# Rescheduling the PEER top-k steps so that they span a tile's lookahead and its own expert loop

A Trainium2 kernel in raw Bass, reviewed for correctness before it was run.

## The reference

~~~python
import math
import jax, jax.numpy as jnp
from jax import lax
import numpy as np
D_MODEL = 1024
BATCH = 1
SEQ = 512
DEPTH = 1
CONV_CH = 512
CONV_K = 3
N_HEADS = 8
HEAD_DIM = 64
N_KV = 2
HPG = N_HEADS // N_KV
ATTN_W = N_HEADS * HEAD_DIM
KV_W = N_KV * HEAD_DIM
MIX_W = CONV_CH + ATTN_W
CMP_BLOCK = 32
CMP_STRIDE = 16
CMP_HIDDEN = 256
SEL_BLOCK = 64
SEL_TOP = 16
WINDOW = 512
Q_BLOCK = 64
N_GATES = 3 * N_HEADS
PEER_HEADS = 8
PEER_NKEYS = 128
PEER_EXPERTS = PEER_NKEYS * PEER_NKEYS
PEER_DKEY = 256
PEER_TOPK = 16
PEER_CHUNK = 128
EPS = 1e-6
NEG_INF = -1e30
FORCE = 1e4
COL_SIZES = [CONV_CH, CONV_CH, CONV_CH, ATTN_W, KV_W, KV_W, KV_W, KV_W, KV_W, KV_W, N_GATES]
IN_COLS = sum(COL_SIZES)
SPLIT_POINTS = list(np.cumsum(COL_SIZES)[:-1])
kernel_name = "hybrid_conv_nsa_peer_layer"
def rms_norm(x, g):
    x32 = x.astype(jnp.float32)
    y = x32 * lax.rsqrt(jnp.mean(x32 * x32, axis=-1, keepdims=True) + EPS)
    return (y * g.astype(jnp.float32)).astype(x.dtype)
def masked_softmax(s, valid):
    s = jnp.where(valid, s.astype(jnp.float32), NEG_INF)
    return jax.nn.softmax(s, axis=-1)
def short_conv(z, w):
    c = z.shape[-1]
    return lax.conv_general_dilated(
        z, w[:, None, :].astype(z.dtype), window_strides=(1,),
        padding=[(CONV_K - 1, 0)], dimension_numbers=("NWC", "WIO", "NWC"),
        feature_group_count=c)
def compress_blocks(k, pos, w1, w2):
    b, s = k.shape[0], k.shape[1]
    n_cmp = (s - CMP_BLOCK) // CMP_STRIDE + 1
    idx = (jnp.arange(n_cmp) * CMP_STRIDE)[:, None] + jnp.arange(CMP_BLOCK)[None, :]
    blocks = k[:, idx] + pos[None, None, :, None, :]
    flat = blocks.transpose(0, 1, 3, 2, 4).reshape(b, n_cmp, N_KV, CMP_BLOCK * HEAD_DIM)
    return jax.nn.gelu(flat @ w1) @ w2
def nsa(q, kc, vc, ks, vs, kw, vw, gates):
    b, s = q.shape[0], q.shape[1]
    dt = q.dtype
    n_cmp = kc.shape[1]
    n_sel = s // SEL_BLOCK
    n_top = min(SEL_TOP, n_sel)
    scale = HEAD_DIM ** -0.5
    cmp_start = jnp.arange(n_cmp) * CMP_STRIDE
    cmp_end = cmp_start + CMP_BLOCK - 1
    sel_start = jnp.arange(n_sel) * SEL_BLOCK
    overlap = ((cmp_start[:, None] < sel_start[None, :] + SEL_BLOCK)
               & (cmp_start[:, None] + CMP_BLOCK > sel_start[None, :])).astype(jnp.float32)
    ks_blk = ks.reshape(b, n_sel, SEL_BLOCK, N_KV, HEAD_DIM).transpose(0, 3, 1, 2, 4)
    vs_blk = vs.reshape(b, n_sel, SEL_BLOCK, N_KV, HEAD_DIM).transpose(0, 3, 1, 2, 4)
    kw_pad = jnp.pad(kw, ((0, 0), (WINDOW, 0), (0, 0), (0, 0)))
    vw_pad = jnp.pad(vw, ((0, 0), (WINDOW, 0), (0, 0), (0, 0)))
    gather_blocks = jax.vmap(jax.vmap(lambda kb, ix: kb[ix]))
    j = jnp.arange(n_sel)
    def block(i):
        t0 = i * Q_BLOCK
        tq = t0 + jnp.arange(Q_BLOCK)
        qb = lax.dynamic_slice_in_dim(q, t0, Q_BLOCK, axis=1).reshape(b, Q_BLOCK, N_KV, HPG, HEAD_DIM)
        s_c = jnp.einsum('bqghd,bngd->bghqn', qb, kc).astype(jnp.float32) * scale
        valid_c = cmp_end[None, :] <= tq[:, None]
        has_c = jnp.any(valid_c, axis=-1).astype(jnp.float32)[:, None]
        p_c = masked_softmax(s_c, valid_c) * has_c
        o_c = jnp.einsum('bghqn,bngd->bqghd', p_c.astype(dt), vc)
        imp = jnp.einsum('bghqn,nj->bgqj', p_c, overlap)
        qblk = tq // SEL_BLOCK
        forced = (j[None, :] == 0) | (j[None, :] == qblk[:, None]) | (j[None, :] == qblk[:, None] - 1)
        imp = jnp.where(j[None, :] > qblk[:, None], -FORCE, imp + jnp.where(forced, FORCE, 0.0))
        _, sel = lax.top_k(imp, n_top)
        k_sel = gather_blocks(ks_blk, sel)
        v_sel = gather_blocks(vs_blk, sel).reshape(b, N_KV, Q_BLOCK, n_top * SEL_BLOCK, HEAD_DIM)
        kpos = sel[..., None] * SEL_BLOCK + jnp.arange(SEL_BLOCK)
        valid_s = (kpos <= tq[None, None, :, None, None]).reshape(b, N_KV, Q_BLOCK, n_top * SEL_BLOCK)
        s_s = jnp.einsum('bqghd,bgqnkd->bghqnk', qb, k_sel).reshape(
            b, N_KV, HPG, Q_BLOCK, n_top * SEL_BLOCK).astype(jnp.float32) * scale
        p_s = masked_softmax(s_s, valid_s[:, :, None])
        o_s = jnp.einsum('bghqm,bgqmd->bqghd', p_s.astype(dt), v_sel)
        kwb = lax.dynamic_slice_in_dim(kw_pad, t0, WINDOW + Q_BLOCK, axis=1)
        vwb = lax.dynamic_slice_in_dim(vw_pad, t0, WINDOW + Q_BLOCK, axis=1)
        tk = t0 - WINDOW + jnp.arange(WINDOW + Q_BLOCK)
        valid_w = (tk[None, :] <= tq[:, None]) & (tk[None, :] > tq[:, None] - WINDOW) & (tk[None, :] >= 0)
        s_w = jnp.einsum('bqghd,bkgd->bghqk', qb, kwb).astype(jnp.float32) * scale
        p_w = masked_softmax(s_w, valid_w)
        o_w = jnp.einsum('bghqk,bkgd->bqghd', p_w.astype(dt), vwb)
        g = lax.dynamic_slice_in_dim(gates, t0, Q_BLOCK, axis=1).reshape(b, Q_BLOCK, N_KV, HPG, 3).astype(dt)
        o = g[..., 0:1] * o_c + g[..., 1:2] * o_s + g[..., 2:3] * o_w
        return o.reshape(b, Q_BLOCK, ATTN_W)
    out = lax.map(block, jnp.arange(s // Q_BLOCK))
    return out.transpose(1, 0, 2, 3).reshape(b, s, ATTN_W)
def peer(xn, wq, subkeys, u, v):
    b, s, d = xn.shape
    t = b * s
    xt = xn.reshape(t, d)
    q = (xt @ wq).reshape(t, PEER_HEADS, 2, PEER_DKEY // 2)
    sc = jnp.einsum('thcd,hcnd->thcn', q, subkeys).astype(jnp.float32)
    sv, si = lax.top_k(sc, PEER_TOPK)
    cand = (sv[:, :, 0, :, None] + sv[:, :, 1, None, :]).reshape(t, PEER_HEADS, PEER_TOPK * PEER_TOPK)
    best, bi = lax.top_k(cand, PEER_TOPK)
    i1 = jnp.take_along_axis(si[:, :, 0], bi // PEER_TOPK, axis=-1)
    i2 = jnp.take_along_axis(si[:, :, 1], bi % PEER_TOPK, axis=-1)
    eidx = (i1 * PEER_NKEYS + i2).reshape(t, PEER_HEADS * PEER_TOPK)
    gate = jax.nn.softmax(best, axis=-1).reshape(t, PEER_HEADS * PEER_TOPK).astype(xn.dtype)
    n_c = t // PEER_CHUNK
    def chunk(args):
        xc, ec, gc = args
        h = jnp.einsum('td,tkd->tk', xc, u[ec])
        a = gc * jax.nn.gelu(h)
        return jnp.einsum('tk,tkd->td', a, v[ec])
    out = lax.map(chunk, (xt.reshape(n_c, PEER_CHUNK, d),
                          eidx.reshape(n_c, PEER_CHUNK, PEER_HEADS * PEER_TOPK),
                          gate.reshape(n_c, PEER_CHUNK, PEER_HEADS * PEER_TOPK)))
    return out.reshape(b, s, d)
def setup_inputs(seed: int = 0) -> dict:
    key = jax.random.key(seed)
    ks = jax.random.split(key, 20)
    f32 = jnp.float32
    nrm = lambda k, shape, sc: jax.random.normal(k, shape, f32) * sc
    L = DEPTH
    return {
        "x": nrm(ks[0], (BATCH, SEQ, D_MODEL), 1.0),
        "ln1": 1.0 + nrm(ks[1], (L, D_MODEL), 0.02),
        "w_in": nrm(ks[2], (L, D_MODEL, IN_COLS), D_MODEL ** -0.5),
        "conv_w": nrm(ks[3], (L, CONV_K, CONV_CH), CONV_K ** -0.5),
        "cmp_pos_k": nrm(ks[4], (L, CMP_BLOCK, HEAD_DIM), 0.1),
        "cmp_pos_v": nrm(ks[5], (L, CMP_BLOCK, HEAD_DIM), 0.1),
        "cmp_k_w1": nrm(ks[6], (L, CMP_BLOCK * HEAD_DIM, CMP_HIDDEN), (CMP_BLOCK * HEAD_DIM) ** -0.5),
        "cmp_k_w2": nrm(ks[7], (L, CMP_HIDDEN, HEAD_DIM), CMP_HIDDEN ** -0.5),
        "cmp_v_w1": nrm(ks[8], (L, CMP_BLOCK * HEAD_DIM, CMP_HIDDEN), (CMP_BLOCK * HEAD_DIM) ** -0.5),
        "cmp_v_w2": nrm(ks[9], (L, CMP_HIDDEN, HEAD_DIM), CMP_HIDDEN ** -0.5),
        "gn_conv": 1.0 + nrm(ks[10], (L, CONV_CH), 0.02),
        "gn_attn": 1.0 + nrm(ks[11], (L, ATTN_W), 0.02),
        "w_out": nrm(ks[12], (L, MIX_W, D_MODEL), MIX_W ** -0.5),
        "ln2": 1.0 + nrm(ks[13], (L, D_MODEL), 0.02),
        "peer_wq": nrm(ks[14], (L, D_MODEL, PEER_HEADS * PEER_DKEY), D_MODEL ** -0.5),
        "peer_subkeys": nrm(ks[15], (L, PEER_HEADS, 2, PEER_NKEYS, PEER_DKEY // 2), (PEER_DKEY // 2) ** -0.5),
        "peer_u": nrm(ks[16], (L, PEER_EXPERTS, D_MODEL), D_MODEL ** -0.5),
        "peer_v": nrm(ks[17], (L, PEER_EXPERTS, D_MODEL), 0.5),
        "ln_f": 1.0 + nrm(ks[18], (D_MODEL,), 0.02),
    }
def reference(x, ln1, w_in, conv_w, cmp_pos_k, cmp_pos_v, cmp_k_w1, cmp_k_w2, cmp_v_w1, cmp_v_w2,
              gn_conv, gn_attn, w_out, ln2, peer_wq, peer_subkeys, peer_u, peer_v, ln_f):
    b, s, _ = x.shape
    h = x
    for l in range(DEPTH):
        xn = rms_norm(h, ln1[l])
        proj = xn @ w_in[l]
        c_h, c_b, c_c, q, kc, vc, ksl, vsl, kwn, vwn, g = jnp.split(proj, SPLIT_POINTS, axis=-1)
        conv_out = c_b * short_conv(c_c * c_h, conv_w[l])
        r = lambda t: t.reshape(b, s, N_KV, HEAD_DIM)
        kc_c = compress_blocks(r(kc), cmp_pos_k[l], cmp_k_w1[l], cmp_k_w2[l])
        vc_c = compress_blocks(r(vc), cmp_pos_v[l], cmp_v_w1[l], cmp_v_w2[l])
        gates = jax.nn.sigmoid(g.astype(jnp.float32)).reshape(b, s, N_HEADS, 3)
        attn_out = nsa(q.reshape(b, s, N_HEADS, HEAD_DIM), kc_c, vc_c, r(ksl), r(vsl), r(kwn), r(vwn), gates)
        mix = jnp.concatenate([rms_norm(conv_out, gn_conv[l]), rms_norm(attn_out, gn_attn[l])], axis=-1)
        h = h + mix @ w_out[l]
        h = h + peer(rms_norm(h, ln2[l]), peer_wq[l], peer_subkeys[l], peer_u[l], peer_v[l])
    return rms_norm(h, ln_f)
_drawn_inputs = setup_inputs
def setup_inputs(seed=0):
    import zlib
    import numpy as np
    out = dict(_drawn_inputs(seed))
    spreads = {}
    factors = {'cmp_pos_k': 2.694, 'ln_f': 2.903}
    for name, (base, spread) in spreads.items():
        noise = np.random.default_rng([zlib.crc32(name.encode()), seed]).standard_normal(out[name].shape)
        drawn = base * np.exp(spread * noise) if base else spread * noise
        out[name] = __import__('jax').numpy.asarray(drawn.astype(out[name].dtype))
    for name, factor in factors.items():
        out[name] = (out[name] * factor).astype(out[name].dtype)
    return out
~~~

## The kernel before

This version passed the check below.

Parts that the change does not touch are left out, as marked.

~~~python
from contextlib import ExitStack
import numpy as np
import concourse.bass as bass
from concourse import mybir
F32 = mybir.dt.float32
F32R = mybir.dt.float32r
U32 = mybir.dt.uint32
ALU = mybir.AluOpType
ACT = mybir.ActivationFunctionType
AX_X = mybir.AxisListType.X
P = 128
SEQ, D = 512, 1024
TILES = SEQ // P
DC = D // P
HEADS, GROUPS, HD = 8, 2, 64
HPG = HEADS // GROUPS
NB = 32
NCMP = (SEQ - 32) // 16 + 1
NBLK = GROUPS * NCMP
LPAIRS = 16
CC = 4
PH = 8
HC = 2 * PH
TOPK = 16
KTOT = PH * TOPK
EPS = 1e-6
NEG = -1e30
GELU_C = float(np.sqrt(2.0 / np.pi))
RING = 8
GRP = 4
GPE = 3
ITERS = KTOT // RING
SLOTS = 4
STREAM1 = (["kc", "vc", "ks", "kw", "q0", "q1", "q2", "q3", "v0", "v1"]
           + ["h0", "c0", "b0"] + [f"w1k{i}" for i in range(4)] + [f"w1v{i}" for i in range(4)]
           + [f"{s}{c}" for c in range(1, CC) for s in "hcb"])
N1 = len(STREAM1)
NSP = 3
SPLIT = [n for n, name in enumerate(STREAM1) if name[:2] != "w1"]
BRANCH_HEADS = [(b, h) for b in range(2) for h in (0, 4, 1, 5, 2, 6, 3, 7)]
NBH = len(BRANCH_HEADS)
GAPS = 2 * ITERS - 1
def front_plan(cmp=0):
    plan = [{"pe": [], "act": [], "dve": []} for _ in range(GAPS)]
    def put(gap, engine, *step):
        plan[gap][engine].append(step)
    put(cmp, "pe", "cmp_scores")
    put(cmp + 1, "dve", "cmp_shift")
    put(cmp + 1, "act", "cmp_exp")
    put(cmp + 1, "pe", "cmp_turn")
    put(cmp + 2, "dve", "cmp_coef")
    put(cmp + 2, "act", "cmp_turned")
    put(cmp + 2, "pe", "cmp_values")
    put(cmp + 3, "dve", "cmp_out")
    pairs = NBH // 2
    for gap in range(3, 3 + pairs + 2):
        two = lambda pair: (2 * pair, 2 * pair + 1) if 0 <= pair < pairs else ()
        for n in two(gap - 4):
            put(gap, "dve", "max", n)
        for n in two(gap - 5):
            put(gap, "act", "turned", n)
            put(gap, "pe", "values", n)
        for n in two(gap - 4):
            put(gap, "act", "exp", n)
            put(gap, "pe", "turn", n)
        for n in two(gap - 3):
            put(gap, "pe", "scores", n)
    put(5 + pairs // 2, "dve", "branch", 0)
    put(12, "pe", "yc", 0)
    put(12, "pe", "yc", 1)
    put(13, "dve", "branch", 1)
    put(13, "dve", "att_norm")
    put(13, "pe", "att_turn")
    put(13, "dve", "add_yc", 0)
    put(13, "dve", "add_yc", 1)
    put(14, "dve", "att_turned")
    put(14, "pe", "ya", 0)
    put(14, "pe", "ya", 1)
    put(15, "dve", "norm2")
    put(15, "pe", "x2_turn")
    put(16, "act", "x2_turned")
    put(16, "dve", "x2_scale")
    for h in range(PH):
        put(17 + h, "act", "pq_out", h)
        put(17 + h, "pe", "ps", h)
        put(18 + h, "act", "ps_out", h)
    for h in range(PH):
        put(16 + h, "pe", "pq", h)
    for n in range(3 * PH):
        gap, h = 19 + n // 2, n // 3
        put(gap, "dve", ("keys", "cand", "place")[n % 3], h)
        if n % 3 == 1:
            put(gap, "act", "best_exp", h)
        if n % 3 == 0 and h:
            put(gap, "dve", "gates", h - 1)
    put(GAPS - 1, "dve", "gates", PH - 1)
    return plan
def conv_plan(plan):
    for k in range(4, 3 * CC):
        plan[k - 1]["act"].insert(0, ("split", CONV0 + k))
        plan[k - 1]["dve"].append(("split", CONV0 + k))
    for c in range(1, CC):
        for k in range(3):
            plan[3 * c + k]["pe"].insert(0, ("conv", 3 * c + k))
        plan[3 * c + 1]["act"].append(("conv_in", c))
        plan[3 * c + 2]["dve"].append(("conv_mix", c))
        plan[3 * c + 3]["dve"].append(("conv_gate", c))
        plan[3 * c + 3]["act"].append(("conv_out", c))
    last = 3 * CC
    plan[last]["pe"].insert(plan[last]["pe"].index(("yc", 0)), ("conv_squares",))
    plan[last + 1]["dve"].insert(0, ("conv_rstd",))
def schedule():
    plan = front_plan()
    engines = ("pe", "act", "dve")
    first = front_plan(4)
    conv_plan(first)
    ahead = [{e: [(0, s) for s in gap[e]] for e in engines} for gap in first[:START]]
    done = [("place", 0), ("gates", 0)]
    ahead.append({"pe": [], "act": [], "dve": [(0, s) for s in done]})
    inside = [[{e: [] for e in engines} for _ in range(GAPS)] for _ in range(TILES)]
    for gap in range(START, GAPS):
        for e in engines:
            inside[0][gap - START][e] += [(0, s) for s in plan[gap][e] if s not in done]
    for t in range(TILES - 1):
        for gap in range(GAPS):
            for e in engines:
                inside[t][gap][e] += [(t + 1, s) for s in plan[gap][e]]
    for t in range(1, TILES):
        inside[t][1]["dve"].append((t - 1, ("final_norm",)))
    return ahead, inside
CONV0 = 10
START = 20
AHEAD, INSIDE = schedule()
def wide_order():
    names = ["kc", "vc", "ks", "kw", "q0", "q1", "q2", "q3", "va", "vb", "gt", "hidk", "hidv", "kcc", "vcc"]
    for gap in AHEAD + [gap for tile in INSIDE for gap in tile]:
        for t, step in gap["pe"]:
            if step[0] == "cmp_scores":
                names += [("sc", t, 0), ("sc", t, 1)]
            elif step[0] == "cmp_values":
                names += [("oc", t)]
            elif step[0] == "conv_squares":
                names += ["ssq"]
            elif step[0] in ("scores", "yc", "ya", "pq", "ps"):
                names += [(step[0], t, step[1])]
    return {name: n for n, name in enumerate(names)}
def turn_order():
    names = [("x", t, i) for t in range(TILES) for i in range(2)]
    names += ["hid"]
    for gap in AHEAD + [gap for tile in INSIDE for gap in tile]:
        for t, step in gap["pe"]:
            if step[0] == "cmp_turn":
                names += [("pc", t)]
            elif step[0] == "turn":
                names += [("p", t, step[1])]
            elif step[0] == "att_turn":
                names += [("at", t)]
            elif step[0] == "x2_turn":
                names += [("x2", t, 0), ("x2", t, 1)]
    return {name: n for n, name in enumerate(names)}
def layer(nc, A, out):
    WIDE, TURN = wide_order(), turn_order()
    with ExitStack() as ctx:
        where = {}
        def sb(name, shape, dt=F32):
            where[name] = -(-nc.sbuf_base // 32) * 32
            return ctx.enter_context(nc.sbuf_tensor(name, shape, dt))
        def over(name, shape, host, at=0):
            return nc.alloc_sbuf_tensor_at(name, shape, F32R, offset=where[host] + 4 * at)
        def sem(name):
            return ctx.enter_context(nc.semaphore(name))
        wide = ctx.enter_context(nc.psum_tensor("wide", [P, 2, 512], F32))
        turn = ctx.enter_context(nc.psum_tensor("turn", [P, 2, 512], F32))
        att_ps = ctx.enter_context(nc.psum_tensor("att_ps", [P, 2, 512], F32))
        acc = ctx.enter_context(nc.psum_tensor("acc", [P, 2, 512], F32))
        ring = sb("ring", [P, RING, 2 * D])
        w_out = sb("w_out_sb", [P, DC, D])
        xh = sb("xh", [P, 2, D])
        xn2 = sb("xn2", [P, 2, D])
        keys_s = sb("keys_s", [P, PH, 2, P])
        stream = sb("stream", [P, SLOTS, D])
        subk = sb("subk", [P, HC, P])
        qT = sb("qT", [P, HPG, SEQ])
        kT = sb("kT", [P, 2, SEQ])
        vtok = sb("vtok", [P, TILES, 2, P])
        convT = sb("convT", [P, CC, SEQ])
        ln2 = sb("ln2_sb", [P, D])
        lnf = sb("lnf", [P, D])
        ident = sb("ident", [P, P])
        causal = sb("causal", [P, P])
        cmask = sb("cmask", [P, TILES, NB])
        has_c = sb("has_c", [P, 1])
        iota16 = sb("iota16", [P, TOPK])
        iota16i = sb("iota16i", [P, TOPK], mybir.dt.int32)
        mean_col = sb("mean_col", [P, 1])
        convw = sb("convw", [P, CC, 3])
        gnc = sb("gnc", [P, CC])
        gna = sb("gna", [P, CC])
        pos = sb("pos", [P, 2, LPAIRS])
        sig = sb("sig", [P, TILES, 3, HEADS])
        kcc = sb("kcc", [P, NB])
        vbd = sb("vbd", [P, GROUPS, HPG, HD])
        stat = sb("stat", [P, 8])
        newton = sb("newton", [P, 3, TILES])
        rstd_c = sb("rstd_c", [P, TILES])
        rstd_2 = sb("rstd_2", [P, 2])
        mean_x = sb("mean_x", [P, TILES])
        rstd_x = sb("rstd_x", [P, TILES])
        probs = sb("probs", [P, 2, 512])
        probsT = sb("probsT", [P, 2, 512])
        attn = sb("attn", [P, 512])
        atmp = sb("atmp", [P, 512])
        attT = sb("attT", [P, 512])
        xT2 = probs[:, :, :].rearrange("p a b -> p (a b)")
        pq = probsT
        pcs = sb("pcs", [P, GROUPS, HPG, NB])
        pcT = sb("pcT", [P, GROUPS, P])
        cmax = sb("cmax", [P, HEADS])
        csum = sb("csum", [P, HEADS])
        nmax = sb("nmax", [P, NBH])
        sums = sb("sums", [P, 2, HEADS])
        coef = sb("coef", [P, HEADS])
        cand = sb("cand", [P, TOPK, TOPK])
        onehot = atmp[:, :].rearrange("p (c k j) -> p c k j", c=2, k=TOPK)
        sv = sb("sv", [P, 2, TOPK])
        si = sb("si", [P, 2, TOPK], U32)
        sif = sb("sif", [P, 2, TOPK])
        best = sb("best", [P, TOPK])
        bi = sb("bi", [P, TOPK], U32)
        bhl = sb("bhl", [P, 2, TOPK], U32)
        bhlf = sb("bhlf", [P, 2, TOPK])
        ij = sb("ij", [P, 2, TOPK])
        bdiff = sb("bdiff", [P, TOPK])
        bexp = sb("bexp", [P, 2, TOPK])
        bsum = sb("bsum", [P, 2])
        brec = sb("brec", [P, 1])
        idx = sb("idx", [P, TILES, KTOT], U32)
        gate = sb("gate", [P, TILES * KTOT])
        ph = sb("ph", [P, 2, GRP])
        pt1 = sb("pt1", [P, GRP])
        pt2 = sb("pt2", [P, GRP])
        pt3 = sb("pt3", [P, GRP])
        pth = sb("pth", [P, 2, GRP])
        pa = sb("pa", [P, 2, GRP])
        diag = sb("diag", [P, GPE, P])
        flat = ring[:, :, :].rearrange("p a b -> p (a b)")
        xs = flat[:, 0:4096].rearrange("p (t d) -> p t d", t=TILES)
        xw = [flat[:, 4096 + t * D:4096 + (t + 1) * D] for t in range(3)] + [probsT[:, :, :].rearrange("p a b -> p (a b)")]
        sq_x = probs[:, :, :].rearrange("p a b -> p (a b)")
        xn = [over("xn_hi", [P, DC, SEQ], "ring", 8192), over("xn_lo", [P, DC, SEQ], "w_out_sb", CC * D)]
        w_parts = [[over(f"w_{part}{k}", [P, D], host, i * D) for i, part in enumerate(("hi", "lo"))]
                   for k, host in enumerate(("keys_s", "xh", "xn2"))]
        wg = flat[:, 7808:8000]
        wg_parts = [over("wg_hi", [P, DC, 24], "ring", 8000), over("wg_lo", [P, DC, 24], "ring", 4128)]
        ln1 = convT[:, 0:2, :].rearrange("p a s -> p (a s)")
        kvc = flat[:, 12288:13312].rearrange("p (a s) -> p a s", a=2)
        kv2 = flat[:, 13312:15360].rearrange("p (a g s) -> p a g s", a=2, g=GROUPS)
        kvb = flat[:, 5120:7104].rearrange("p (a m n) -> p a m n", a=2, m=LPAIRS)
        w2k = flat[:, 7424:7680].rearrange("p (h n) -> p h n", h=2)
        w2v = flat[:, 7680:7808].rearrange("p (h n) -> p h n", h=2)
        hx = flat[:, 3088:3600].rearrange("p (a h) -> p a h", a=2)
        ht = flat[:, 3600:4112].rearrange("p (a h) -> p a h", a=2)
        hidk = flat[:, 15616:15744].rearrange("p (h g n) -> p h g n", h=2, g=GROUPS)
        hidv = flat[:, 15744:16256].rearrange("p (h g j n) -> p h g j n", h=2, g=GROUPS, j=HPG)
        zc = flat[:, 0:1040].rearrange("p (a s) -> p a s", a=2)
        chs = flat[:, 1040:2064].rearrange("p (a s) -> p a s", a=2)
        cacc = flat[:, 2064:3088].rearrange("p (a s) -> p a s", a=2)
        sqc = flat[:, 3088:4112].rearrange("p (a s) -> p a s", a=2)
        sqsum = flat[:, 4112:4624]
        cout = flat[:, 6144:7168].rearrange("p (a s) -> p a s", a=2)
        params = sem("params")
        ln1_in = sem("ln1_in")
        x_in = [sem(f"x_in{t}") for t in range(TILES)]
        xh_in = [sem(f"xh_in{i}") for i in range(2)]
        w_out_in = [sem(f"w_out_in{i}") for i in range(2)]
        streamed = [sem(f"streamed{i}") for i in range(SLOTS)]
        stream_used = sem("stream_used")
        consts = sem("consts")
        wide_full = [sem(f"wide_full{i}") for i in range(2)]
        wide_free = [sem(f"wide_free{i}") for i in range(2)]
        turn_full = [sem(f"turn_full{i}") for i in range(2)]
        turn_free = [sem(f"turn_free{i}") for i in range(2)]
        vorder = sem("vorder")
        x_squared = sem("x_squared")
        rstd_ready = sem("rstd_ready")
        xw_ready = sem("xw_ready")
        xs_ready = [sem(f"xs_ready{i}") for i in range(2)]
        xn_hi = sem("xn_hi")
        w_hi = sem("w_hi")
        w_lo = sem("w_lo")
        w_parts_used = sem("w_parts_used")
        wg_hi = sem("wg_hi")
        wg_lo = sem("wg_lo")
        kvb_ready = sem("kvb_ready")
        kv2_in = sem("kv2_in")
        hid_poly = sem("hid_poly")
        hid_tanh = sem("hid_tanh")
        hid_out = sem("hid_out")
        conv_ready = sem("conv_ready")
        sq_added = sem("sq_added")
        conv_full = [sem(f"conv_full{i}") for i in range(2)]
        conv_free = [sem(f"conv_free{i}") for i in range(2)]
        cmp_shifted = sem("cmp_shifted")
        cmp_exp = sem("cmp_exp")
        max_ready = sem("max_ready")
        pv_done = sem("pv_done")
        att_free = sem("att_free")
        attn_ready = sem("attn_ready")
        keys_used = sem("keys_used")
        bdiff_ready = sem("bdiff_ready")
        bexp_ready = sem("bexp_ready")
        idx_ready = sem("idx_ready")
        xn2_ready = sem("xn2_ready")
        x2_scaled = sem("x2_scaled")
        landed = [sem(f"landed{i}") for i in range(RING)]
        h_ready = sem("h_ready")
        gelu_step = sem("gelu_step")
        tanh_ready = sem("tanh_ready")
        diag_ready = sem("diag_ready")
        combined = sem("combined")
        vcombined = sem("vcombined")
        acc_read = sem("acc_read")
        out_ready = sem("out_ready")
        out_done = sem("out_done")
        N_PARAMS = 10
        def wait_full(eng, full, use):
            eng.wait_ge(full[use % 2], use // 2 + 1)
        def wait_read(eng, free, use):
            eng.wait_ge(free[use % 2], use // 2 + 1)
        def wait_free(eng, free, use):
            if use >= 2:
                eng.wait_ge(free[use % 2], use // 2)
# ... lines 333 to 382 left out
        def _(pool):
# ... lines 384 to 398 left out
            for c in range(CC):
                pool.wait_ge(conv_ready, 2 * c + 1)
                if c == 0:
                    nc.gpsimd.tensor_copy(sqsum, sqc[:, 0, :]).then_inc(sq_added, 1)
                else:
                    pool.wait_ge(sq_added, c)
                    nc.gpsimd.tensor_tensor(sqsum, sqsum, sqc[:, c % 2, :], ALU.add).then_inc(sq_added, 1)
            for t in range(TILES):
                for k in range(KTOT):
                    n = t * KTOT + k
                    if k % TOPK == 0:
                        pool.wait_ge(idx_ready, t * PH + k // TOPK + 1)
                    if n >= RING:
                        group, j = n // GRP - 2, n % GRP
                        if j < GPE:
                            pool.wait_ge(combined, GPE * group + j + 1)
                        else:
                            pool.wait_ge(vcombined, group + 1)
                    nc.gpsimd.indirect_dma_start(
# ... lines 418 to 420 left out
        CONSTS = 14
        @block.scalar
        def _(act):
# ... lines 424 to 504 left out
            def probs_exp(t, n):
# ... lines 506 to 511 left out
                elif t >= 1:
                    wait_full(act, wide_full, WIDE[("pq", t - 1, PH - 1)])
                nc.scalar.activation(probs[:, n % 2, 0:keys], wide[:, use % 2, 0:keys], ACT.Exp,
                                     bias=nmax[:, n:n + 1], accum_out=sums[:, b, h:h + 1]).then_inc(wide_free[use % 2], 1)
# ... lines 516 to 523 left out
            def step(t, name, i=0):
# ... lines 525 to 550 left out
                elif name == "ps_out":
                    if t >= 1:
                        act.wait_ge(keys_used, PH * (t - 1) + i + 1)
                    if i == 0:
                        act.wait_ge(x2_scaled, t + 1)
                    evac(("ps", t, i), keys_s[:, i, :, :].rearrange("p c n -> p (c n)"), scale=rstd_2[:, t % 2:t % 2 + 1],
                         cols=2 * P)
                elif name == "best_exp":
                    act.wait_ge(bdiff_ready, t * PH + i + 1)
                    nc.scalar.activation(bexp[:, i % 2, :], bdiff[:], ACT.Exp,
                                         accum_out=bsum[:, i % 2:i % 2 + 1]).then_inc(bexp_ready, 1)
            def group(i, q, first=False):
                act.wait_ge(gelu_step, 10 * i + 5 * q + 3)
                nc.scalar.activation(pth[:, q, :], pt3[:], ACT.Tanh, scale=GELU_C).then_inc(tanh_ready, 1)
                act.wait_ge(gelu_step, 10 * i + 5 * q + 5)
                for j in range(GPE):
                    if not first:
                        act.wait_ge(combined, 2 * GPE * i + GPE * q + j + 1 - GPE)
                    nc.scalar.activation(diag[:, j, :], ident[:], ACT.Copy,
# ... lines 570 to 572 left out
        def _(pe):
            held = [None, 1]
            parts = ((0, 0), (0, 1), (1, 0))
            def piece(n):
                pe.wait_ge(streamed[n % SLOTS], 16 * (n // SLOTS + 1))
                return stream[:, n % SLOTS, :]
            def let_go(ins):
                if held[0]:
                    ins.then_inc(held[0], held[1])
                held[:] = None, 1
            def split_piece(name, chunks=DC):
                m = SPLIT.index(STREAM1.index(name))
                pe.wait_ge(w_lo, m + 1)
                return [z[:].rearrange("p (c n) -> p c n", c=chunks) for z in w_parts[m % NSP]]
            def transposes(name, srcs, rows=P):
                use = TURN[name]
# ... lines 589 to 599 left out
            def channels(name, banks, full, free, use):
                w = split_piece(name)
                wait_free(pe, free, use)
                for c in range(DC):
                    for a, b in parts:
                        ins = nc.tensor.matmul(banks[:, use % 2, :], w[a][:, c, :], xn[b][:, c, :],
                                               start=(c == 0 and (a, b) == parts[0]),
                                               stop=(c == DC - 1 and (a, b) == parts[-1]))
                        let_go(ins)
                ins.then_inc(full[use % 2], 1)
                held[0] = w_parts_used
            def tokens(out, t, w):
                for c in range(DC):
                    for a, b in parts:
                        ins = nc.tensor.matmul(out, xn[b][:, c, t * P:(t + 1) * P], w[c][a],
                                               start=(c == 0 and (a, b) == parts[0]),
                                               stop=(c == DC - 1 and (a, b) == parts[-1]))
                        let_go(ins)
                return ins
            for name in ("kc", "vc", "ks", "kw", "q0", "q1", "q2", "q3"):
                channels(name, wide, wide_full, wide_free, WIDE[name])
            halves = [split_piece(name, CC) for name in ("v0", "v1")]
            w = [[z[:, c % CC, :] for z in halves[c // CC]] for c in range(DC)]
            for name, first in (("va", 0), ("vb", 2)):
                use = WIDE[name]
                wait_free(pe, wide_free, use)
                for k in range(2):
                    ins = tokens(wide[:, use % 2, k * 256:(k + 1) * 256], first + k, w)
                ins.then_inc(wide_full[use % 2], 1)
            held[0], held[1] = w_parts_used, 2
# ... lines 630 to 635 left out
            def hidden(a):
# ... lines 637 to 640 left out
                for m in range(LPAIRS):
# ... lines 642 to 645 left out
                    let_go(ins)
                    held[0] = stream_used if m % 4 == 3 else None
                ins.then_inc(wide_full[use % 2], 1)
            hidden(0)
# ... lines 650 to 699 left out
            def step(t, name, i=0):
# ... lines 701 to 745 left out
                elif name in ("yc", "ya"):
# ... lines 747 to 753 left out
                    for c in range(CC):
                        lhs = convT[:, c, t * P:(t + 1) * P] if name == "yc" else attT[:, c * P:(c + 1) * P]
                        ins = nc.tensor.matmul(wide[:, use % 2, :], lhs,
                                               w_out[:, c + CC * (name == "ya"), i * 512:(i + 1) * 512],
# ... lines 758 to 777 left out
                elif name == "ps":
# ... lines 779 to 785 left out
                    ins.then_inc(wide_full[use % 2], 1)
            def group(i, q, first=False, start=False, stop=False):
                for j in range(GPE):
                    pe.wait_ge(diag_ready, 2 * GPE * i + GPE * q + j + 1)
                    for half in range(2):
                        ins = nc.tensor.matmul(acc[:, half, :], diag[:, j, :],
                                               ring[:, q * GRP + j, D + half * 512:D + (half + 1) * 512],
                                               start=start and j == 0, stop=stop and j == GPE - 1,
                                               skip_group_check=True)
                    ins.then_inc(combined, 1)
            def edge(i, q):
                start, stop = (i % ITERS, q) == (0, 0), (i % ITERS, q) == (ITERS - 1, 1)
                if start and i:
                    pe.wait_ge(acc_read, 2 * (i // ITERS))
                group(i, q, start=start, stop=stop)
            run_plan("pe", step, group, nc.tensor.Fori, edge)
        @block.vector
        def _(dve):
# ... lines 804 to 809 left out
            def bcast(ap, n):
                return ap.unsqueeze(2).to_broadcast([ap.shape[0], ap.shape[1], n])
            def rstd(dst, mean, last=None):
                n = dst.shape[1]
# ... lines 814 to 817 left out
                for step in range(3):
                    if n == 1:
                        then(v.tensor_scalar(e, y, y, xh, ALU.mult, ALU.mult))
                    else:
                        then(v.tensor_tensor(e, y, y, ALU.mult))
                        then(v.tensor_tensor(e, e, xh, ALU.mult))
                    ins = v.scalar_tensor_tensor(dst if step == 2 else y, e, -1.5, y, ALU.add, ALU.mult)
                    if step == 2 and last is not None:
                        ins.then_inc(last, 1)
                    else:
                        then(ins)
            dve.wait_ge(consts, CONSTS)
# ... lines 830 to 864 left out
            for a in range(2):
                for g in range(GROUPS):
                    src = kv2[:, a, g, 0:SEQ]
                    for half in range(2):
                        n0 = half * 16
                        pairs = src[:, n0:n0 + 16 * NCMP].rearrange("p (n m r) -> p m n r", n=NCMP, m=8)[:, :, :, 0]
                        ins = v.tensor_tensor(kvb[:, a, 8 * half:8 * half + 8, g * NCMP:(g + 1) * NCMP], pairs,
                                              bcast(pos[:, a, 8 * half:8 * half + 8], NCMP), ALU.add)
                ins.then_inc(kvb_ready, 1)
            for m in range(8, CONV0 + NSP):
# ... lines 875 to 897 left out
            for a in range(2):
                for hh in range(2):
                    o = (2 * a + hh) * NBLK
                    src = turn[:, use % 2, o:o + NBLK].rearrange("p (g n) -> p g n", g=GROUPS)
                    for dst in ([hidk[:, hh, :, 0:NCMP]] if a == 0 else
                                [hidv[:, hh, :, j, 0:NCMP] for j in range(HPG)]):
                        ins = v.tensor_scalar(dst, src, 0.5, None, ALU.mult)
# ... lines 905 to 936 left out
            def row_max(t, n):
                use = WIDE[("scores", t, n)]
                wait_full(dve, wide_full, use)
                own = wide[:, use % 2, t * P:(t + 1) * P]
                then(v.tensor_tensor(own, own, causal[:], ALU.add))
                if n == 0 and t >= 1:
                    wait_read(dve, wide_free, WIDE[("scores", t - 1, NBH - 1)])
                v.tensor_reduce(nmax[:, n:n + 1], wide[:, use % 2, 0:(t + 1) * P], AX_X, ALU.max,
# ... lines 945 to 955 left out
            def candidates(t, h):
                v.tensor_tensor(cand[:], bcast(sv[:, 0, :], TOPK), sv[:, 1:2, :].to_broadcast([P, TOPK, TOPK]),
                                ALU.add).then_inc(keys_used, 1)
                dve.wait_ge(keys_used, t * PH + h + 1)
                top16(cand[:, :, :].rearrange("p a b -> p (a b)"), best, bi)
                m = t * PH + h
                if m >= 1:
                    dve.wait_ge(bexp_ready, m)
                v.tensor_scalar(bdiff[:], best[:], best[:, 0:1], None, ALU.subtract).then_inc(bdiff_ready, 1)
            def place(t, h):
                then(v.tensor_scalar(bhl[:, 0, :], bi[:], 4, None, ALU.logical_shift_right))
                then(v.tensor_scalar(bhl[:, 1, :], bi[:], 15, None, ALU.bitwise_and))
# ... lines 968 to 975 left out
                v.scalar_tensor_tensor(idx[:, t, h * TOPK:(h + 1) * TOPK], ij[:, 0, :], float(P), ij[:, 1, :],
                                       ALU.mult, ALU.add).then_inc(idx_ready, 1)
            def gates(t, h):
                m = t * PH + h
                dve.wait_ge(bexp_ready, m + 1)
                then(v.reciprocal(brec[:], bsum[:, h % 2:h % 2 + 1]))
                then(v.tensor_scalar(gate[:, m * TOPK:(m + 1) * TOPK], bexp[:, h % 2, :], brec[:], 0.5, ALU.mult,
                                     ALU.mult))
            def step(t, name, i=0):
                xhh = xh[:, t % 2, i * 512:(i + 1) * 512] if i < 2 else None
                if name == "cmp_shift":
                    for g in range(GROUPS):
# ... lines 988 to 1044 left out
                elif name == "norm2":
                    if t >= 2:
                        dve.wait_ge(out_done, 16 * (t - 1))
                    for half in range(2):
                        cols = slice(half * 512, (half + 1) * 512)
                        use = WIDE[("ya", t, half)]
                        wait_full(dve, wide_full, use)
                        wait_read(dve, wide_free, WIDE[("yc", t, half)])
                        v.tensor_tensor(xh[:, t % 2, cols], xh[:, t % 2, cols], wide[:, use % 2, :],
                                        ALU.add).then_inc(wide_free[use % 2], 1)
                        wait_read(dve, wide_free, use)
                        v.tensor_tensor(xn2[:, t % 2, cols], xh[:, t % 2, cols], ln2[:, cols],
                                        ALU.mult).then_inc(xn2_ready, 1)
                    for half in range(2):
                        h1 = xh[:, t % 2, half * 512:(half + 1) * 512]
                        then(v.tensor_tensor_reduce(atmp[:], h1, h1, 1.0 / D, 0.0, ALU.mult, ALU.add,
                                                    stat[:, half:half + 1]))
                    then(v.tensor_tensor(stat[:, 0:1], stat[:, 0:1], stat[:, 1:2], ALU.add))
                    rstd(rstd_2[:, t % 2:t % 2 + 1], stat[:, 0:1])
# ... lines 1064 to 1073 left out
                elif name == "cand":
                    candidates(t, i)
                elif name == "place":
                    place(t, i)
                elif name == "gates":
                    gates(t, i)
            def group(i, q, first=False, t=None):
                xt = xn2[:, t % 2, :]
                for j in range(GRP):
# ... lines 1083 to 1097 left out
                dve.wait_ge(gelu_step, 10 * i + 5 * q + 5)
                if not first:
                    dve.wait_ge(vcombined, 2 * i + q)
                v.scalar_tensor_tensor(xh[:, t % 2, :], ring[:, q * GRP + GPE, D:2 * D], pa[:, q, GPE:GPE + 1],
                                       xh[:, t % 2, :], ALU.mult, ALU.add).then_inc(vcombined, 1)
            def finish(t):
                dve.wait_ge(combined, (t + 1) * 2 * ITERS * GPE)
                dve.wait_ge(vcombined, (t + 1) * 2 * ITERS)
                for half in range(2):
                    cols = slice(half * 512, (half + 1) * 512)
                    v.tensor_tensor(xh[:, t % 2, cols], xh[:, t % 2, cols], acc[:, half, :],
                                    ALU.add).then_inc(acc_read, 1)
                dve.wait_ge(acc_read, 2 * (t + 1))
# ... lines 1111 to 1119 left out
def run_plan(engine, step, group, fori, edge=None, finish=None):
    def one(t, i, q):
        if edge is not None and (i % ITERS, q) in ((0, 0), (ITERS - 1, 1)):
            edge(i, q)
        elif finish is not None:
            group(i, q, first=(i + q == 0), t=t)
        else:
            group(i, q, first=(i + q == 0))
    for gap in AHEAD:
        for tile, s in gap[engine]:
            step(tile, *s)
    for t in range(TILES):
        steps = {g: INSIDE[t][g][engine] for g in range(GAPS)}
        n = 0
        while n < 2 * ITERS:
            end = n
            while end < 2 * ITERS and not (end > n and steps.get(end - 1)) and not (edge and end == 2 * ITERS - 1):
                end += 1
            iters = (end - n) // 2
            if n % 2 == 0 and iters >= 2 and n > 0:
                with fori(t * ITERS + n // 2, t * ITERS + n // 2 + iters) as i:
                    for q in range(2):
                        group(i, q, **({"t": t} if finish is not None else {}))
                n += 2 * iters
            else:
                one(t, t * ITERS + n // 2, n % 2)
                n += 1
            for tile, s in steps.get(n - 1, []):
                step(tile, *s)
        if finish is not None:
            finish(t)
def kernel(x, ln1, w_in, conv_w, cmp_pos_k, cmp_pos_v, cmp_k_w1, cmp_k_w2, cmp_v_w1, cmp_v_w2,
# ... lines 1152 to 1160 left out
    def rows(w):
        return np.asarray(w).reshape(-1, P, w.shape[1]).transpose(1, 0, 2)
    def pack(name):
        if name in ("kc", "vc", "ks", "kw"):
            return rows(col[name])
        if name[0] == "v":
            w = rows(np.concatenate([col["vs"], col["vw"]], axis=1))
            return w[:, CC * int(name[1]):CC * (int(name[1]) + 1), :]
        if name[0] == "q":
            j = int(name[1])
            w = np.asarray(col["q"]).reshape(D, GROUPS, HPG, HD)[:, :, j, :].reshape(D, P)
            return rows(w)
        if name[:2] == "w1":
            w = (cmp_k_w1 if name[2] == "k" else cmp_v_w1)[0]
            return rows(w)[:, 4 * int(name[3]):4 * int(name[3]) + 4, :]
        c = int(name[1])
        return rows(col[name[0]][:, c * P:(c + 1) * P])
    def columns(a):
        return np.asarray(a).reshape(-1, P).T
    arrays = {
        "x": x,
# ... lines 1182 to 1199 left out
    aps = {name: nc.dram_tensor(name + "_dram", a.shape, mybir.dt.from_np(a.dtype), kind="ExternalInput").ap()
           for name, a in arrays.items()}
    out = nc.dram_tensor("out_dram", (1, SEQ, D), F32, kind="ExternalOutput").ap()
    layer(nc, aps, out)
    r = run_bass_kernel_spmd(nc, [{name + "_dram": a for name, a in arrays.items()}], core_ids=[0])
    return r.results[0]["out_dram"]
~~~

## The change

Previously all eight heads' top-k steps for the next tile were packed into gaps 19 to 30 of the current tile's expert loop, two steps to a gap. The change spreads them out. Heads 0 to 3 of a later tile stay in the previous tile's last twelve gaps, one step each, and heads 4 to 7 move into the tile's own loop, ahead of the gathers that need them. Tile 0 gets its own spacing through `first_topk`, and `gates` now sits beside `place` of the same head.

~~~diff
--- before.py
+++ after.py
@@ -39,10 +39,17 @@
 SPLIT = [n for n, name in enumerate(STREAM1) if name[:2] != "w1"]
 BRANCH_HEADS = [(b, h) for b in range(2) for h in (0, 4, 1, 5, 2, 6, 3, 7)]
 NBH = len(BRANCH_HEADS)
 GAPS = 2 * ITERS - 1
-def front_plan(cmp=0):
-    plan = [{"pe": [], "act": [], "dve": []} for _ in range(GAPS)]
+START = 20
+def first_topk(n):
+    h = n // 3
+    return (19 + n // 2 if h == 0 else START + (n - 3) // 2 if h == 1 else START + n - 3)
+def later_topk(n):
+    half = 3 * PH // 2
+    return GAPS - half + n if n < half else GAPS + (n - half) * 3 // 2
+def front_plan(cmp=0, topk=later_topk):
+    plan = [{"pe": [], "act": [], "dve": []} for _ in range(2 * GAPS)]
     def put(gap, engine, *step):
         plan[gap][engine].append(step)
     put(cmp, "pe", "cmp_scores")
     put(cmp + 1, "dve", "cmp_shift")
@@ -86,15 +93,14 @@
         put(18 + h, "act", "ps_out", h)
     for h in range(PH):
         put(16 + h, "pe", "pq", h)
     for n in range(3 * PH):
-        gap, h = 19 + n // 2, n // 3
+        gap, h = topk(n), n // 3
         put(gap, "dve", ("keys", "cand", "place")[n % 3], h)
         if n % 3 == 1:
             put(gap, "act", "best_exp", h)
-        if n % 3 == 0 and h:
-            put(gap, "dve", "gates", h - 1)
-    put(GAPS - 1, "dve", "gates", PH - 1)
+        if n % 3 == 2:
+            put(gap, "dve", "gates", h)
     return plan
 def conv_plan(plan):
     for k in range(4, 3 * CC):
         plan[k - 1]["act"].insert(0, ("split", CONV0 + k))
@@ -109,28 +115,26 @@
     last = 3 * CC
     plan[last]["pe"].insert(plan[last]["pe"].index(("yc", 0)), ("conv_squares",))
     plan[last + 1]["dve"].insert(0, ("conv_rstd",))
 def schedule():
-    plan = front_plan()
+    plan, first = front_plan(), front_plan(4, first_topk)
+    conv_plan(first)
     engines = ("pe", "act", "dve")
-    first = front_plan(4)
-    conv_plan(first)
+    done = [("place", 0), ("gates", 0)]
     ahead = [{e: [(0, s) for s in gap[e]] for e in engines} for gap in first[:START]]
-    done = [("place", 0), ("gates", 0)]
     ahead.append({"pe": [], "act": [], "dve": [(0, s) for s in done]})
     inside = [[{e: [] for e in engines} for _ in range(GAPS)] for _ in range(TILES)]
-    for gap in range(START, GAPS):
-        for e in engines:
-            inside[0][gap - START][e] += [(0, s) for s in plan[gap][e] if s not in done]
-    for t in range(TILES - 1):
+    for t in range(TILES):
         for gap in range(GAPS):
             for e in engines:
-                inside[t][gap][e] += [(t + 1, s) for s in plan[gap][e]]
+                own = first[START + gap] if t == 0 else plan[GAPS + gap]
+                inside[t][gap][e] += [(t, s) for s in own[e] if t or s not in done]
+                if t < TILES - 1:
+                    inside[t][gap][e] += [(t + 1, s) for s in plan[gap][e]]
     for t in range(1, TILES):
         inside[t][1]["dve"].append((t - 1, ("final_norm",)))
     return ahead, inside
 CONV0 = 10
-START = 20
 AHEAD, INSIDE = schedule()
 def wide_order():
     names = ["kc", "vc", "ks", "kw", "q0", "q1", "q2", "q3", "va", "vb", "gt", "hidk", "hidv", "kcc", "vcc"]
     for gap in AHEAD + [gap for tile in INSIDE for gap in tile]:
~~~

## The check

The check is the build for the chip, then a run in the instruction-level simulator with its race detector on. The run must end, and the outputs must be finite and agree with the reference within bounds. The ways it can end:

A. it passes
B. a data race: two accesses to the same memory (SBUF, PSUM or DRAM) that nothing orders, a PSUM bank conflict among them
C. a semaphore race: a wait that different increments can meet, or an increment or clear that is not ordered with a wait and can change what the wait sees
D. deadlock or hang: instructions wait on each other for ever, whether the build finds the cycle, the simulator stops, or the run times out
E. NaN or inf turns up in an output or on the way
F. wrong values: finite, but they differ from the reference by more than the check allows
G. a read of memory that was never written or still holds another tile's data, or an access out of bounds
H. the build refuses the kernel: no space, an operand or instruction that the hardware rules do not allow, or a check of the builder such as low-precision accumulation
I. the chip stops the program with an error

## The review, before the run

**Plan bounds.** `GAPS` is 31. `later_topk` gives gaps 19..30 for n = 0..11 and 31..47 for n = 12..23. `first_topk` ends at 20 + 23 - 3 = 40. The plan now has 62 entries, and `first[START + gap]` reaches index 50, so nothing is dropped. `done` is filtered for tile 0 only, so `place 0` and `gates 0` run once, from `AHEAD`. No PE step moves, so `WIDE` and `TURN` numbering is unchanged.

**Gather supply.** Pool waits on `idx_ready` at `t * PH + k // TOPK + 1`. Head h feeds groups 4h to 4h+3.
- Later tiles place heads 4..7 after groups 3, 7, 12 and 16, before groups 16, 20, 24 and 28.
- Tile 0 places head 1 at gap 1 and head h >= 2 at gap 3h-1, before group 4h.
- `place(0,7)` at gap 20 precedes `place(1,0)` at gap 21, so the count stays in head order. No deadlock here.

**keys_s reuse.** `ps_out(t+1, h)` at gap 18+h waits on `keys_used` >= `PH * t + h + 1`. The matching `cand(t, h)` is earlier: gap 19 at the latest in tile 0 against gap 25, and gap 15 in later tiles. Safe, with no cycle.

**bexp and bdiff.** `best_exp` stays in `cand`'s gap, and `gates` is always in a later gap. Slots alternate by `i % 2`. `gates(h)` now precedes `cand(h+1)` on the vector engine, so slot reuse is safe. `candidates` waits for `bexp_ready` >= m before it overwrites `bdiff`.

**Gate reads.** Each head's gate columns are written in the gap that places its indices, before its first group.

**atmp.** `onehot` aliases `atmp`, and `place(0,5)` now lands at gap 14, between `att_norm` and `att_turned`. This is safe if the PE transposes read `attn`, as the names suggest. Those lines are not shown, so a small race risk remains.

**sv, si, sif: the least trustworthy place.** Each is a single buffer, e.g. `si = sb("si", [P, 2, TOPK], U32)`. One head's `keys`, `cand`, `place` must therefore finish before the next head's `keys`. All three run on the vector engine, so only plan order protects them.
- Within one plan, n is monotone, so the order holds.
- For t >= 1, the tile's own work ends at gap 16 and the next tile's starts at gap 19, so the order holds.
- For tile 0, n = 21, 22, 23 (head 7) give 38, 39, 40, which are gaps 18, 19 and 20 of `inside[0]`. Tile 1's n = 0 is `GAPS - half + 0` = 19, also in `inside[0]`.

`schedule` appends own steps first, then tile t+1's. The relevant vector order is:
- gap 19: `cand(0,7)`, then `keys(1,0)`
- gap 20: `place(0,7)`, `gates(0,7)`, then `cand(1,0)`

`keys(1,0)` replaces the key values and indices before `place(0,7)` turns `bi` into expert numbers. `candidates` is fully visible and saves nothing from `si`. The copy into `sif` must be in `keys` or `place`, and either way `place(0,7)` sees tile 1 head 0's keys. `bi` and `bexp` still belong to tile 0 head 7, so the gates are right and the expert rows are wrong.

**How it shows.** The accesses are on one engine, in order and separated by group 20, whose waits on the vector engine's own `gelu_step` increments cover the earlier ones, so the race detector has nothing to report. The wrong indices are still key numbers 0..127, so `idx` stays below 16384 and the gather stays in bounds. Every value is finite and all counts match.

All 128 tokens of tile 0 get 16 of their 128 experts wrong. With `peer_v` at scale 0.5, one head contributes very roughly 0.05 to 0.1 per element, against a hidden state of order 1.5. That is an error of several percent in a quarter of the rows, far above the rounding of this fp32 kernel. The old plan avoided it: tile 0 finished at gap 10 of `inside[0]`.

Chances: A 3%, B 5%, C 1%, D 2%, E 0.5%, F 87%, G 0.5%, H 0.5%, I 0.5%.

Forecast: F

## The result

The version gave wrong values.

~~~text
output 0 (1, 512, 1024): relative error 4.142e-02 (under 2e-2 is asked for); farthest at (0, 90, 762): -1.1992089748382568 for 0.9496539831161499
~~~

## The repair

A later version passed the same check. Against the failing version:

~~~diff
--- before.py
+++ after.py
@@ -37,19 +37,20 @@
 N1 = len(STREAM1)
 NSP = 3
 SPLIT = [n for n, name in enumerate(STREAM1) if name[:2] != "w1"]
 BRANCH_HEADS = [(b, h) for b in range(2) for h in (0, 4, 1, 5, 2, 6, 3, 7)]
 NBH = len(BRANCH_HEADS)
 GAPS = 2 * ITERS - 1
 START = 20
 def first_topk(n):
     h = n // 3
-    return (19 + n // 2 if h == 0 else START + (n - 3) // 2 if h == 1 else START + n - 3)
+    return (19 + n // 2 if h == 0 else START + (n - 3) // 2 if h == 1 else
+            START + 3 + (n - 6) * 15 // 17)
 def later_topk(n):
     half = 3 * PH // 2
     return GAPS - half + n if n < half else GAPS + (n - half) * 3 // 2
 def front_plan(cmp=0, topk=later_topk):
     plan = [{"pe": [], "act": [], "dve": []} for _ in range(2 * GAPS)]
     def put(gap, engine, *step):
         plan[gap][engine].append(step)
     put(cmp, "pe", "cmp_scores")
     put(cmp + 1, "dve", "cmp_shift")
~~~

## Why

The fault is an overlap between two top-k chains that share one set of buffers. `sv`, `si` and `sif` are single tiles, for example `si = sb("si", [P, 2, TOPK], U32)`. One head's `keys`, `cand` and `place` must therefore finish before any other head's `keys` runs. All three are vector-engine steps, so plan order is the only protection.

For tile 0, `first_topk` returns `START + n - 3` for heads 2 to 7. With `START` = 20, head 7 (n = 21, 22, 23) gets 38, 39 and 40. `schedule` takes `first[START + gap]` for tile 0, so these are gaps 18, 19 and 20 of `inside[0]`.

The same list receives tile 1's early steps from `plan[gap]`. There `later_topk(0)` is `GAPS - half + n` = 31 - 12 + 0 = 19. Own steps are added to a gap first, so the vector order is:

- gap 18: `keys(0,7)`
- gap 19: `cand(0,7)`, then `keys(1,0)`
- gap 20: `place(0,7)`, `gates(0,7)`, then `cand(1,0)`

`keys(1,0)` replaces the stored key numbers before `place(0,7)` converts its picks. `bi` still belongs to tile 0 head 7, because `cand(1,0)` comes later. `place(0,7)` thus applies one head's positions to another head's key numbers and writes wrong rows into `idx`. `gate` is right, since `bexp` and `bsum` are untouched. Pool then gathers the wrong experts for head 7 of tile 0.

Nothing in this order is a race, and every semaphore count is met. The key numbers are still valid, so the gather stays in bounds. What remains is a finite error. The farthest element, `(0, 90, 762)`, is token 90, which is in tile 0 (tokens 0 to 127).

The repair has one effective change, the last branch of `first_topk`: `START + 3 + (n - 6) * 15 // 17`. For n = 21, 22, 23 the integer products give 13, 14 and 15, so head 7 falls at gaps 16, 17 and 18. All of it now precedes `keys(1,0)` at gap 19. The start is unchanged at n = 6 (gap 3 in both versions), and every later step is at the same gap or earlier, so each head's indices still arrive before its gathers. Where two heads meet in one gap (n = 14 and 15, gap 10), the loop over n puts `place` and `gates` before the next `keys`.

This cures the fault rather than hiding it: the overlap is gone and the check passes. Splitting the return over two lines is formatting. `later_topk` needed no change, since a later tile's own chain ends at 47 - 31 = gap 16.

The bodies of `keys` and most of `place` are left out, so it is not settled whether `si` or `sif` carries the wrong numbers. The message gives one position, so it does not show by itself that the error is confined to tile 0.

## On a chip

Yes: a chip would gather the same wrong expert rows and give finite wrong output with no error. The steps run in this order on one engine by the schedule code, and the Trainium skill's page "TensorE: Matmul & The Clock Gate" describes the VectorE queue as strict FIFO, so timing would not undo it. No chip run is shown.

## The review in hindsight

The review was right in letter and cause. The deciding step was to list the single-buffered tiles, then evaluate both spacing functions at their ends and put them on one gap axis: head 7 at gaps 18 to 20 against tile 1's start at 19. Checking that own steps are appended first, and that `candidates` saves nothing from `si`, closed the case without the omitted lines.

The size estimate was loose. It put one head at "very roughly 0.05 to 0.1 per element" against about 1.5, in a quarter of the rows. If the measure is a root-mean-square over all rows, that halves to about 1.7 to 3.3 percent, which straddles the bound of 2e-2. It also left out that swapping experts both removes the right contribution and adds a wrong one. The observed 4.142e-02 lies above that range. The comparison with fp32 rounding alone did not establish that a check would fail.

The `atmp` suspicion was rightly kept small and conditional: the run reached the output comparison, with no race reported. The repair also moves `place(0,5)` from gap 14 to gap 12, before `att_norm`, so the passing run does not test the old placement.

## What to carry to other kernels

When a schedule is stretched so that two tiles' stages share a loop, list every buffer with a single copy and compute the last step of the old user and the first step of the new one on the same axis. Do it for each special-case spacing, such as the first tile's, and not only for the steady state. Accesses that one engine makes in a definite but wrong order gave the race detector nothing to report here: only the comparison with the reference caught them.
